# A change to a kernel

A Trainium2 kernel in raw Bass. Each change is traced through the code before it is run; then its result is given, and at the end why.

## The inputs

From the reference program:

~~~python
D_MODEL = 1024
BATCH = 1
SEQ = 256
DEPTH = 2
CHUNK = 64
Q_BLOCK = 128
HEAD_DIM = 64
NEG_INF = -1e30
LN_EPS = 1e-5
RMS_EPS = 1e-6
MLA_HEADS = 8
MLA_Q_RANK = 384
MLA_KV_RANK = 256
MLA_NOPE = 64
MLA_ROPE = 32
MLA_V = 64
ROPE_THETA = 10000.0
SWA_HEADS = 8
SWA_KV_HEADS = 2
SWA_WINDOW = 128
SWA_LEFT_CHUNKS = SWA_WINDOW // CHUNK
FOX_HEADS = 8
CK_HEADS = 8
CK_LEFT_CHUNKS = 8
REL_MAX = 256
REL_TABLE = REL_MAX + CHUNK
D_FF = -(-8 * D_MODEL // (3 * 256)) * 256
DEEPNORM_ALPHA = (2 * DEPTH) ** 0.25
DEEPNORM_BETA = (8 * DEPTH) ** -0.25
AB_SPLITS = (MLA_Q_RANK, MLA_KV_RANK, MLA_ROPE, SWA_HEADS * HEAD_DIM, SWA_KV_HEADS * HEAD_DIM, SWA_KV_HEADS * HEAD_DIM)
CD_SPLITS = (FOX_HEADS * HEAD_DIM,) * 3 + (FOX_HEADS,) + (CK_HEADS * HEAD_DIM,) * 3
AB_MIX = MLA_HEADS * MLA_V + SWA_HEADS * HEAD_DIM
CD_MIX = (FOX_HEADS + CK_HEADS) * HEAD_DIM
DEPTH_2 = 1
HEAD_DIM_2 = 128
MOBA_HEADS = 6
MOBA_BLOCK = 256
MOBA_TOPK = 3
MOBA_QCHUNK = 32
GMLP_GROUPS = 6
def setup_inputs(seed=0):
    out = dict(first_inputs(seed))
    for name, value in second_inputs(seed + 1).items():
        if name != "x":
            out[name + "_2"] = value
    return out
def setup_inputs(seed=0):
    import zlib
    import numpy as np
    out = dict(_drawn_inputs(seed))
    spreads = {}
    factors = {'ab_q_norm': 8.0,
     'ab_kv_norm': 8.0,
     'ab_sinks': 8.0,
     'cd_rel_bias': 7.386,
     'mem_norm_g_2': 8.0,
     'gmlp_ln_g_2': 5.837,
     'b_spatial_2': 4.113}
    for name, (base, spread) in spreads.items():
        noise = np.random.default_rng([zlib.crc32(name.encode()), seed]).standard_normal(out[name].shape)
        drawn = base * np.exp(spread * noise) if base else spread * noise
        out[name] = jnp.asarray(drawn.astype(out[name].dtype))
    for name, factor in factors.items():
        out[name] = (out[name] * factor).astype(out[name].dtype)
    return out
~~~

## The kernel

This version passes the check below. Parts that the changes do not touch are left out, as marked.

~~~python
from collections import namedtuple
from contextlib import ExitStack
import numpy as np
import concourse.bass as bass
from concourse import mybir
F32 = mybir.dt.float32
F32R = mybir.dt.float32r
ACT = mybir.ActivationFunctionType
ALU = mybir.AluOpType
P = 128
TT = 2
S = TT * P
D = 1024
CH = 64
MASKED = -1e30
HALF_D = D // 2
MLA_H, MLA_NOPE, MLA_ROPE, MLA_V = 8, 64, 32, 64
MLA_D = MLA_NOPE + MLA_ROPE
Q_RANK, KV_RANK = 384, 256
SWA_H, SWA_KV, HD = 8, 2, 64
# ... lines 21 to 30 left out
NS = 4
# ... lines 32 to 55 left out
    plan, at = {}, 0
# ... lines 57 to 68 left out
def plan_slots():
    owner, slots, previous = {}, [], []
    base, extra = tuple(range(NS)), tuple(range(NS, WS))
    for g in GEMMS.values():
        chunks = g.steps * g.kc // g.kp
        for n in range(chunks):
# ... lines 75 to 85 left out
            owner[s] = g.c0 + n
    return slots, previous
W_SLOT, FREED_BY = plan_slots()
def plan_stages():
    stages, uses, previous, owner, count = [], [], [], {}, {}
    for g in GEMMS.values():
        for n in range(g.steps * g.kc // g.kp):
            apart = g.name[:2] == "up" and n < TAIL
            s = NS + n if apart else min(range(NS), key=lambda m: owner.get(m, -1))
            stages.append(s)
            previous.append(owner.get(s, -1))
            owner[s] = g.c0 + n
# ... lines 98 to 101 left out
LEAD = NS
# ... lines 103 to 115 left out
def last_user(h):
    first = h - h % 2 if paired(h) else h
    return max([m for m in range(first) if qk_buffer(m) == qk_buffer(h)], default=-1)
# ... lines 119 to 126 left out
def build_program(nc, d, out):
    with ExitStack() as ctx:
        def sb(name, shape, dt=F32):
            return ctx.enter_context(nc.sbuf_tensor(name, shape, dt))
        def sem(name):
            return ctx.enter_context(nc.semaphore(name))
        stage = sb("stage", [P, NS, SLOT])
        base_hi = sb("base_hi", [P, NS, SLOT], F32R)
        base_lo = sb("base_lo", [P, NS, SLOT], F32R)
        xt_hi = sb("xt_hi", [P, 8, S], F32R)
        xt_lo = sb("xt_lo", [P, 8, S], F32R)
        ht_at = nc.sbuf_base
        ht_hi = sb("ht_hi", [P, 22, S], F32R)
        ht_lo = sb("ht_lo", [P, 22, S], F32R)
        late_at = ht_at + 4 * 14 * S
        late_stage = [nc.alloc_sbuf_tensor_at(f"late_stage{n}", [P, 2, SLOT], F32, offset=late_at + n * 4 * 22 * S)
                      for n in range(2)]
        fox_table = nc.alloc_sbuf_tensor_at("fox_table", [P, FOX_H, 384], F32, offset=ht_at + 4 * (22 + 8) * S)
        fox_rows = nc.dram_tensor("fox_rows", [FOX_H, S], F32, kind="Internal").ap()
        x = sb("x", [P, TT, D])
        arena_at = nc.sbuf_base
        arena = sb("arena", [P, ARENA])
        extra_hi = nc.alloc_sbuf_tensor_at("extra_hi", [P, NS, SLOT], F32R, offset=arena_at + 4 * EXTRA)
        extra_lo = nc.alloc_sbuf_tensor_at("extra_lo", [P, NS, SLOT], F32R, offset=arena_at + 4 * (EXTRA + NS * SLOT))
        ident = sb("ident", [P, P])
        masks = sb("masks", [P, 2, 384])
        no_mask = sb("no_mask", [P, 256])
# ... lines 154 to 156 left out
        ln_par = sb("ln_par", [P, 2, D])
        row_g = sb("row_g", [P, D])
        rope = sb("rope", [P, 4, TT, 16])
# ... lines 160 to 163 left out
        cum_k = sb("cum_k", [P, S])
# ... lines 165 to 169 left out
        psum = ctx.enter_context(nc.psum_tensor("psum", [P, 8, 512], F32))
        TURN_BANKS = {"cq": (2, 3), "ckv": (2, 3), "o0a": (0, 1), "o1a": (0, 1)}
        QK_BANK, LOGIT_BANK, PT_BANK, O_BANK = 4, 5, 6, 7
        def turn_bank(name, g):
            return psum[:, TURN_BANKS.get(name, (4, 5))[g % 2], :]
        def turn_parts(name, tiles):
            kc, g0 = TURNS[name]
            per = -(-kc // 4)
            return [(g0 + t * per + q, t, 4 * q, min(4, kc - 4 * q)) for t in tiles for q in range(per)]
        staged = [sem(f"staged{s}") for s in range(2 * NS)]
# ... lines 180 to 192 left out
        constants_set = sem("constants_set")
        mla_ready, moba_ready = sem("mla_ready"), sem("moba_ready")
        f_abs, f_ln, log_f_ready, cum_ready, cum_copied = (sem("f_abs"), sem("f_ln"), sem("log_f_ready"),
                                                           sem("cum_ready"), sem("cum_copied"))
        rel_ready, wsp_ready = sem("rel_ready"), sem("wsp_ready")
        fox_stored, fox_spread, fox_masked = sem("fox_stored"), sem("fox_spread"), sem("fox_masked")
# ... lines 199 to 205 stand in the diff
        def cols(at, width):
            return arena[:, at:at + width]
        def region(at, width):
            return arena[:, at:at + TT * width].rearrange("p (t n) -> p t n", t=TT)
        mem_x, o0 = region(O0, D), region(O0, D)
        mem_k, mem_v = region(MEM_K, CW), region(MEM_V, CW)
        proj0, q0, proj1, o1 = region(PROJ0, AB_W), region(Q0, MLA_H * MLA_D), region(PROJ1, CD_W), region(O1, D)
        k0 = arena[:, K0:K0 + TT * MLA_H * MLA_D].rearrange("p (t h n) -> p t h n", t=TT, h=MLA_H)
        v0 = arena[:, V0:V0 + TT * MLA_H * MLA_V].rearrange("p (t h n) -> p t h n", t=TT, h=MLA_H)
        gains = cols(V0, Q_RANK + KV_RANK)
        table = arena[:, TAB:TAB + 8 * 384].rearrange("p (h n) -> p h n", h=8)
        cum_tri = region(CUM, S)
# ... lines 218 to 221 left out
        a2_out = lambda t: a2[:, t, 0:D]
        y2 = region(A2 + 2 * D, D)
# ... lines 224 to 233 left out
        def head_of(h):
# ... lines 235 to 240 left out
            if h < 16:
                h -= 8
                return Head(MLA_D, MLA_D ** -0.5, cut(q0, h * MLA_D, MLA_D), lambda t: k0[:, t, h, :],
                            lambda t: v0[:, t, h, :], masks[:, 0, :], False, cut(o0, SWA_H * HD + h * MLA_V, MLA_V),
# ... lines 245 to 254 left out
            if h < 38:
                h -= 32
                return Head(HD2, HD2 ** -0.5, cut(a2, h * HD2, HD2), cut(a2, AW + h * HD2, HD2),
                            cut(a2, 2 * AW + h * HD2, HD2), masks[:, 1, :], False, cut(a2, h * HD2, HD2),
# ... lines 259 to 269 left out
        def keys0(hd):
            return S if hd.full else P
        def w_hi(c, at, n):
            s = W_SLOT[c]
            return base_hi[:, s, at:at + n] if s < NS else extra_hi[:, s - NS, at:at + n]
        def w_lo(c, at, n):
            s = W_SLOT[c]
            return base_lo[:, s, at:at + n] if s < NS else extra_lo[:, s - NS, at:at + n]
        def stage_of(c, w):
            s = STAGE[c]
            return stage[:, s, 0:w] if s < NS else late_stage[s // 2 % 2][:, s % 2, 0:w]
        def read(name, steps):
            u = GEMMS[name].u0 + steps - 1
            return acc_free[u % 2], TT * (u // 2 + 1)
# ... lines 284 to 293 stand in the diff
                    sp.wait_ge(lo_done, STAGE_LAST[c] + 1)
                sp.dma_start(stage_of(c, WIDTH[c]), d["w_" + g.name][n]).then_inc(staged[STAGE[c]], 16)
            for g in GEMMS.values():
                if g.name[:2] == "up":
                    users = GEMMS["ukv" if g.name == "up0" else "down0"]
                    sp.wait_ge(chunk_used, users.c0 + users.steps * users.kc // users.kp)
                if g.name == "up1":
# ... lines 301 to 308 stand in the diff
                    sp.wait_ge(rms_done, 9 + 2 * t + j)
                    sp.dma_start(out[t * P:(t + 1) * P, cut], a2_out(t)[:, cut]).then_inc(stored, 16)
            sp.wait_ge(stored, 16 * 2 * TT)
        @block.gpsimd
        def _(pool):
            def load(name, dst, src):
                pool.dma_start(dst, src).then_inc(loaded[name], 16)
            def row(src, n):
                return bass.AP(tensor=src.tensor, offset=src.offset, ap=[[0, P], [1, n]])
            pool.memset(no_mask[:, :], 0.0).then_inc(constants_set, 1)
            pool.wait_ge(hi_done, 2)
            load("mem_g", row_g[:, :], row(d["mem_norm_g"], D))
            load("mem", mem_x, d["mem"].rearrange("(t p) n -> p t n", t=TT))
            load("gains", gains, row(d["gains"], Q_RANK + KV_RANK))
            load("heads", head_par[:, :, :].rearrange("p a h -> p (a h)"), row(d["head_par"], 16))
            pool.wait_ge(hi_done, 2 * NS)
            load("swa", table, d["swa"])
            load("rope", rope[:, :, :, :], d["rope"])
            pool.wait_ge(hi_done, 3 * NS)
            load("masks", masks[:, :, :], d["masks"])
            load("ln0", ln_par[:, :, :].rearrange("p a n -> p (a n)"),
                 bass.AP(tensor=d["ln"].tensor, offset=0, ap=[[0, P], [1, 2 * D]]))
# ... lines 331 to 333 left out
            pool.wait_ge(loaded["wsp"], 16)
# ... lines 335 to 338 left out
            for h in range(0, CK_H, 2):
                if h:
                    pool.wait_ge(pool_step, h)
                for at, keys in ((0, P), (P, S)):
                    load("rel", probs_t[:, :, at:at + keys],
                         bass.AP(tensor=rel.tensor, offset=h * REL_PITCH, ap=[[1, P], [REL_PITCH, 2], [1, keys]]))
                pool.wait_ge(loaded["rel"], 16 * (h + 2))
                for at, keys in ((0, P), (P, S)):
# ... lines 347 to 351 left out
            pool.memset(table[0:CH, :, P + S - CH:P + S], MASKED).then_inc(rel_ready, 1)
            def spread_decay():
# ... lines 354 to 356 left out
                for n in range(2):
                    pool.dma_start(fox_table[:, 4 * n:4 * n + 4, P:P + S],
                                   bass.AP(tensor=fox_rows.tensor, offset=4 * n * S, ap=[[0, P], [S, 4], [1, S]])
                                   ).then_inc(fox_spread, 16)
                for n in range(2):
                    heads = slice(4 * n, 4 * n + 4)
                    pool.wait_ge(fox_spread, 32)
                    for to, at in ((0, P), (2 * P, 2 * P)):
                        pool.affine_select(out=fox_table[:, heads, to:to + P], in_=fox_table[:, heads, at:at + P],
                                           compare_op=ALU.is_ge, fill=MASKED, base=0, pattern=[[0, 4], [-1, P]],
                                           channel_multiplier=1).then_inc(fox_masked, 1)
            for k in range(1, 4):
# ... lines 369 to 371 left out
                load(f"ln{k}", ln_par[:, :, :].rearrange("p a n -> p (a n)"),
                     bass.AP(tensor=d["ln"].tensor, offset=2 * D * k, ap=[[0, P], [1, 2 * D]]))
# ... lines 374 to 378 left out
            load("final_g", row_g[:, :], row(d["final_g"], D))
        @block.tensor
        def _(pe):
            def turn(name, src, ready, tiles=range(TT)):
                for part in turn_parts(name, tiles):
                    turn_part(part, name, src, ready)
            def turn_tile(name, src, t, ready, count):
                for q, part in enumerate(turn_parts(name, [t])):
                    turn_part(part, name, tile_of(src), [(ready, count + q)])
            def turn_part(part, name, src, ready):
                g, t, k0, w = part
                for s, v in ready:
                    pe.wait_ge(s, v)
                if g >= 2:
                    pe.wait_ge(turn_lo, g - 1)
# ... lines 394 to 400 stand in the diff
                for tiles in passes:
                    if second:
                        second(tiles[0])
                    if u >= 2:
                        pe.wait_ge(acc_free[pair], 2 * (u // 2) - (tiles == (0,)))
# ... lines 406 to 411 stand in the diff
                            for t in tiles:
                                turn_of = turned_by is not None and j == 0 and turned_at(turned_by, t, k)
                                acc = psum[:, 2 * pair + t, 0:g.n]
                                ah, al = hi[:, k0 + k, t * P:(t + 1) * P], lo[:, k0 + k, t * P:(t + 1) * P]
                                pe.wait_ge(hi_done, c + 1)
                                if turn_of:
                                    pe.wait_ge(turn_hi, turn_of)
                                pe.matmul(acc, ah, wh, start=(k == 0), stop=False)
                                pe.wait_ge(lo_done, c + 1)
                                pe.matmul(acc, ah, wl, start=False, stop=False)
                                if turn_of:
                                    pe.wait_ge(turn_lo, turn_of)
                                last = pe.matmul(acc, al, wh, start=False, stop=(k == g.kc - 1))
                        if tiles[-1] == 1:
# ... lines 426 to 435 stand in the diff
                if second is None:
                    pe.wait_ge(acc_free[g.u0 % 2], 2 * (g.u0 // 2))
                if isinstance(turned_by, tuple):
                    pe.wait_ge(turn_lo, turned_at(turned_by, 1, 0))
                spans = [(0, head)] if head else []
                spans += [(k, k + 1) for k in range(head, g.kc - TAIL)]
                if g.kc - TAIL >= head:
                    spans.append((g.kc - TAIL, g.kc))
                def products(k, t, halves):
                    c = g.c0 + k
                    turn_of = turned_at(turned_by, t, k)
                    ah, al = hi[:, k0 + k, t * P:(t + 1) * P], lo[:, k0 + k, t * P:(t + 1) * P]
                    for a, w in ((ah, w_hi), (ah, w_lo), (al, w_hi)):
# ... lines 449 to 455 left out
                        for half in halves:
                            summed = k == g.kc - 1 and a is al
                            last = pe.matmul(psum[:, 2 * ((g.u0 + half) % 2) + t, :], a, w(c, half * 512, 512),
# ... lines 459 to 462 left out
                for first, end in spans:
                    if first == 0 and apart:
# ... lines 465 to 470 left out
                        if between and 0 in between:
                            between[0]()
                        continue
                    for t in range(TT):
                        if t == 0 and first == 0 and not head:
# ... lines 476 to 482 left out
                        if first == 0 and second is not None:
                            second(t)
# ... lines 485 to 487 left out
                        at_end = end - first == TAIL and end == g.kc and (first_turn or t == 1 and g.c0 + end == CHUNKS)
                        for halves in ([0], [1]) if at_end else ([0, 1],):
                            for k in range(first, end):
                                last = products(k, t, halves)
                                if t == 1 and halves[-1] == 1:
                                    last.then_inc(chunk_used, 1)
                                    if between and k in between:
                                        between[k]()
                                    if first_turn and k == end - 3:
                                        first_turn()
            def first_steps(name, turn_name, norm, between):
# ... lines 499 to 503 left out
                def operands(j, t, k):
                    return (psum[:, 2 * ((g.u0 + j) % 2) + t, 0:g.n], g.c0 + j * cps + k // g.kp, k % g.kp * g.n,
                            xt_hi[:, k, t * P:(t + 1) * P], xt_lo[:, k, t * P:(t + 1) * P])
# ... lines 507 to 517 left out
                def by_lo(j, t, m):
# ... lines 519 to 522 left out
                    if t == 1:
                        last.then_inc(chunk_used, 1)
                        if between and j * cps + m in between:
                            between[j * cps + m]()
                first, last = turn_parts(turn_name, [0])
                turn_part(last, turn_name, tile_of(x), [(x_ready, 4 * norm + 2)])
# ... lines 529 to 535 left out
                first, last = turn_parts(turn_name, [1])
                turn_part(first, turn_name, tile_of(x), [(x_ready, 4 * norm + 3)])
                turn_part(last, turn_name, tile_of(x), [(x_ready, 4 * norm + 4)])
# ... lines 539 to 548 left out
            def up(layer):
# ... lines 550 to 552 left out
                def turn_step(j):
# ... lines 554 to 556 left out
                    for k in range(2):
                        for t in range(TT):
                            last = pe.transpose(turn_bank(name, g0 + j)[:, (k * TT + t) * P:(k * TT + t + 1) * P],
                                                h_tile[:, j % 2, t, k * P:(k + 1) * P], ident[:, :])
                    last.then_inc(turned, 1)
                first_steps(g.name, f"f{layer}", 2 * layer, {cps + 1: lambda: turn_step(0)})
                for j in range(2, g.steps):
                    step(g, j, xt_hi, xt_lo, 0, None, {j * cps + 1: lambda: turn_step(j - 1)})
                return lambda: turn_step(g.steps - 1)
            def slot(stream, s):
                lo_h, hi_h = STREAMS[stream]
                h = lo_h + s
                if lo_h <= h < hi_h and not (paired(h) and h % 2):
# ... lines 570 to 580 left out
                    for n, src in enumerate(to_turn(h)):
                        last = pe.transpose(psum[0:src.shape[-1], QK_BANK, n * P:(n + 1) * P], src, ident[:, :])
                    last.then_inc(qk_turned, 1)
                h = lo_h + s - 3
                if lo_h <= h < hi_h:
# ... lines 586 to 592 left out
                    for t in range(TT):
                        kts = range(TT) if hd.full or t else range(1)
                        for kt in kts:
                            n = (kt * TT + t) if hd.full else (t + kt)
                            last = pe.matmul(psum[:, O_BANK, t * dv:(t + 1) * dv],
# ... lines 598 to 601 left out
                if lo_h <= h < hi_h:
# ... lines 603 to 608 left out
                    for n, (kt, t) in enumerate(pairs):
                        at = t * n0 + kt * P
                        last = pe.transpose(psum[:, PT_BANK, n * P:(n + 1) * P], probs[:, h % 2, at:at + P],
                                            ident[:, :])
                    last.then_inc(p_turned, 1)
                h = lo_h + s - 1
                if lo_h <= h < hi_h:
# ... lines 616 to 620 left out
                    for t in range(TT):
                        nk = S if t else n0
                        acc = psum[:, LOGIT_BANK, t * n0:t * n0 + nk]
                        p0, b = (h % 2 * HD if paired(h) else 0), qk_buffer(h)
                        last = pe.matmul(acc, qk_t[p0:p0 + hd.dim, b, t * P:(t + 1) * P],
                                         qk_t[p0:p0 + hd.dim, b, S:S + nk], start=True, stop=True)
                    last.then_inc(logits_ready, 1)
# ... lines 628 to 646 stand in the diff
            gemm("mem_k", ht_hi, ht_lo, 0, None, {n: slots("l0", 7 + n) for n in range(4)})
            def first_results(name, src, heads, free):
                pe.wait_ge(*free)
                turn(name, tile_of(src), [(head_done, heads)])
            gemm("mem_v", ht_hi, ht_lo, 0, None,
                 {0: slots("l0", 11), 1: lambda: [slot("l0", 12), first_results("o0a", o0, 8, read("mem_k", 1))],
                  2: slots("l0", 13), 3: slots("l0", 14)})
            def first_part(name, k):
                part = turn_parts(name, [0])[0]
                return lambda: turn_part(part, name, tile_of(x), [(x_ready, 4 * k + 1)])
            def last_results(name, src, stream, s):
                slots(stream, *s)()
                turn(name, tile_of(src, 4 * P), [(head_done, STREAMS[stream][1])])
            wide("ab_out", xt_hi, xt_lo, ("o0a", "o0b"),
                 between={0: slots("l0", 15), 1: slots("l0", 16), 2: slots("l0", 17),
                          3: lambda: last_results("o0b", o0, "l0", [18])}, first_turn=first_part("f0", 0))
            wide("down0", ht_hi, ht_lo, "h0", between={1: up(0)}, first_turn=first_part("x1", 1))
            def cumulate():
                pe.wait_ge(log_f_ready, 1)
                pe.wait_ge(loaded["cum"], 16)
                for t in range(TT):
                    last = pe.matmul(psum[0:FOX_H, O_BANK, 0:S], log_f[:, 3, t, :], cum_tri[:, t, :],
                                     start=(t == 0), stop=(t == TT - 1))
                last.then_inc(cum_ready, 1)
            first_steps("cd_in", "x1", 1, {7: lambda: [heads_banks("o1a"), cumulate()]})
            gemm("cd_in", xt_hi, xt_lo, 0, None,
                 {**{n: slots("l1", s) for n, s in L1_SLOTS.items()},
                  24: lambda: first_results("o1a", o1, 24, read("cd_in", 6))}, first=2)
            wide("cd_out", ht_hi, ht_lo, ("o1a", "o1b"),
                 between={0: slots("l1", 14), 1: slots("l1", 15), 2: slots("l1", 16),
                          3: lambda: last_results("o1b", o1, "l1", [17, 18])}, first_turn=first_part("f1", 2))
            wide("down1", ht_hi, ht_lo, "h1", between={1: up(1)}, first_turn=first_part("x2", 3))
            first_steps("in_a", "x2", 3, None)
            gemm("in_a", xt_hi, xt_lo, first=2)
# ... lines 681 to 685 left out
            gemm("in_b", xt_hi, xt_lo, 0, None, {2: moba_first, **{2 + s: slots("moba", s) for s in range(1, 9)}})
            gemm("in_b_end", xt_hi, xt_lo)
            def mix(groups):
                for g in groups:
# ... lines 690 to 694 left out
                    pe.matmul(psum[:, PT_BANK + g % 2, 0:S].rearrange("p (t n) -> p t n", t=TT), wsp[:, g, :],
                              b2[:, :, BW + g * P:BW + (g + 1) * P], start=True, stop=True).then_inc(mixed, 1)
            gemm("in_c", xt_hi, xt_lo, 0, None,
                 {0: lambda: turn("a", tile_of(a2), [(head_done, 38)], [0]),
                  1: lambda: turn("a", tile_of(a2), [(head_done, 38)], [1]),
# ... lines 700 to 705 left out
            gemm("gate_a", xt_hi, xt_lo, 0, None, {0: xa_first, **{s: slots("xa", s) for s in range(1, 7)}})
            gemm("branch_a", ht_hi, ht_lo, 0, "a",
                 {0: lambda: turn("b", tile_of(b2), [(gated_b, 6), (head_done, 42)], [0]),
                  1: lambda: turn("b", tile_of(b2), [], [1]),
                  2: lambda: turn("c", tile_of(c2), [(head_done, 42)])})
            gemm("gate_b", xt_hi, xt_lo)
            gemm("branch_b", ht_hi, ht_lo, 6, "b")
            gemm("gate_c", xt_hi, xt_lo)
            wide("branch_c", ht_hi, ht_lo, "c", 12)
            wide("out", xt_hi, xt_lo, "y", head=NS,
                 second=lambda t: turn_tile("y", y2, t, y_ready, 5 + 2 * t))
        @block.scalar
        def _(act):
# ... lines 719 to 729 left out
            def split_to(c):
                while done["chunks"] < min(c, CHUNKS):
                    split_hi(done["chunks"])
                    done["chunks"] += 1
            def gemm(name, evacuate=None, between=None, after=()):
                g = GEMMS[name]
                cps = g.kc // g.kp
                for j in range(g.steps):
                    for n in range(j * cps, (j + 1) * cps):
                        done["due"] = ahead(g.c0 + n)
                        if evacuate is not None and n == (j + 1) * cps - 1:
                            for s, v in after if j == 0 else ():
                                act.wait_ge(s, v)
                            pair = (g.u0 + j) % 2
                            act.wait_ge(chunk_used, g.c0 + n + 1)
                            for t in range(TT):
                                evacuate(j, t, psum[:, 2 * pair + t, :]).then_inc(acc_free[pair], 1)
                        if between and n in between:
                            between[n]()
                        split_to(done["due"])
            def turn(name, hi, k0=0, tiles=range(TT)):
                for part in turn_parts(name, tiles):
                    turn_part(part, name, hi, k0)
            def turn_part(part, name, hi=xt_hi, k0=0):
                g, t, k, w = part
                act.wait_ge(turned, g + 1)
                act.copy(hi[:, k0 + k:k0 + k + w, t * P:(t + 1) * P],
                         turn_bank(name, g)[:, 0:w * P].rearrange("p (k n) -> p k n", k=w)).then_inc(turn_hi, 1)
            def turn_scaled(part, name="x2"):
                g, t, k, w = part
                act.wait_ge(loaded["norm_g"], 16)
                act.wait_ge(turned, g + 1)
                for n in range(w):
                    last = act.activation(xt_hi[:, k + n, t * P:(t + 1) * P], turn_bank(name, g)[:, n * P:(n + 1) * P],
# ... lines 764 to 770 left out
            def wide(name, between=None, beyond=0):
                g = GEMMS[name]
                for k in range(g.kc):
                    done["due"] = min(ahead(g.c0 + k), g.c0 + g.kc + beyond)
                    if between and k in between:
                        between[k]()
                    split_to(done["due"])
            def slot(stream, s):
                lo_h, hi_h = STREAMS[stream]
                h = lo_h + s - 2
                if lo_h <= h < hi_h:
# ... lines 782 to 786 left out
                    act.copy(probs_t[:, h % 2, 0:w], psum[:, PT_BANK, 0:w]).then_inc(p_copied, 1)
                split_to(done["due"])
                h = lo_h + s - 1
                if lo_h <= h < hi_h:
# ... lines 791 to 796 left out
                    for t in range(TT):
                        p = probs[:, h % 2, t * n0:t * n0 + (S if t else n0)]
# ... lines 799 to 803 left out
            def rms(k, src, junk, n, ready, tiles=range(TT)):
                for t in tiles:
# ... lines 806 to 814 left out
            def norm_and_turn(k, name):
                act.preload_act_table(ACT.Sqrt)
                deviation(k, 0)
                turn(name, xt_hi, 0, [0])
                split_to(done["chunks"] + 2)
                deviation(k, 1)
                split_to(done["chunks"] + 2)
                turn(name, xt_hi, 0, [1])
            def copy_to(dst):
                return lambda j, t, acc: act.copy(*dst(j, t, acc))
            def up(layer):
# ... lines 826 to 828 left out
                for j in range(g.steps):
                    for m in range(cps):
                        split_to(ahead(g.c0 + j * cps + m))
                        if m == 1 and j:
                            turn_hidden(layer, j - 1, ht_hi[:, 2 * j - 2:2 * j, :])
                    pair = (g.u0 + j) % 2
                    act.wait_ge(chunk_used, g.c0 + (j + 1) * cps)
                    for t in range(TT):
                        act.activation(u_tile[:, j % 2, t, :], psum[:, 2 * pair + t, 0:256], ACT.Silu
                                       ).then_inc(silu_ready, 1)
# ... lines 839 to 845 stand in the diff
                act.wait_ge(constants_set, 3)
                rms(0, lambda t: mem_x[:, t, :], arena[:, Q0:Q0 + D], D, [(loaded["mem"], 16)])
            def low_rank_norms():
                rms(1, lambda t: proj0[:, t, 0:Q_RANK], arena[:, K0:K0 + Q_RANK], Q_RANK, [read("ab_in", 2)])
                rms(2, lambda t: proj0[:, t, Q_RANK:Q_RANK + KV_RANK], arena[:, K0:K0 + KV_RANK], KV_RANK, [])
            def first_slot():
                act.wait_ge(loaded["heads"], 16)
                slot("l0", 0)
            gemm("ab_in", copy_to(lambda j, t, acc: (proj0[:, t, j * 480:(j + 1) * 480], acc[:, 0:480])),
                 {4: memory_norm, 7: lambda: [turn("mem", ht_hi, 0, [0]), low_rank_norms()],
                  8: lambda: turn("mem", ht_hi, 0, [1]),
# ... lines 857 to 860 left out
            def split_kv(j, t, acc):
                kv = acc.rearrange("p (h n) -> p h n", h=4)
                settle(act.copy(k0[:, t, 4 * j:4 * j + 4, 0:MLA_NOPE], kv[:, :, 0:MLA_NOPE]))
# ... lines 864 to 867 left out
            gemm("mem_v", copy_to(lambda j, t, acc: (mem_v[:, t, :], acc)),
                 {0: slots("l0", 11), 1: lambda: [slot("l0", 12), turn("o0a", xt_hi)],
                  2: slots("l0", 13), 3: slots("l0", 14)})
            wide("ab_out", {0: slots("l0", 15), 1: slots("l0", 16), 2: slots("l0", 17),
                            3: lambda: [slot("l0", 18), turn("o0b", xt_hi, 4)]}, TAIL)
# ... lines 873 to 875 left out
            norm_and_turn(1, "x1")
# ... lines 877 to 890 left out
            for part in turn_parts("x2", [0]):
                turn_scaled(part)
            h_junk = probs[:, :, :].rearrange("p b n -> p (b n)")
            rms(3, lambda t: x[:, t, :], h_junk, D, lambda t: [(x_ready, 14 + 2 * t)], [0])
            split_to(done["chunks"] + 2)
            deviation(3, 1)
            split_to(done["chunks"] + 2)
            for part in turn_parts("x2", [1]):
                turn_scaled(part)
            rms(3, lambda t: x[:, t, :], h_junk, D, lambda t: [(x_ready, 14 + 2 * t)], [1])
# ... lines 901 to 929 left out
            split_to(end + NS - 1)
            turn("y", xt_hi, 0, [0])
            split_to(end + NS)
            turn("y", xt_hi, 0, [1])
            wide("out")
            act.preload_act_table(ACT.Sqrt)
            for t in range(TT):
# ... lines 937 to 941 left out
                act.activation(rms_st[:, 4, 1, t:t + 1], rms_st[:, 4, 0, t:t + 1], ACT.Sqrt, scale=1.0 / D,
                               bias=eps[:, 1:2]).then_inc(rms_sd, 1)
        @block.vector
        def _(dve):
# ... lines 946 to 955 left out
            def split_to(c):
                while done["chunks"] < min(c, CHUNKS):
                    split_lo(done["chunks"])
                    done["chunks"] += 1
            def gemm(name, evacuate=None, between=None):
                g = GEMMS[name]
                cps = g.kc // g.kp
                for j in range(g.steps):
                    for n in range(j * cps, (j + 1) * cps):
                        if evacuate is not None and n == (j + 1) * cps - 1:
                            u = g.u0 + j
                            dve.wait_ge(chunk_used, g.c0 + n + 1)
                            for t in range(TT):
                                evacuate(j, t, psum[:, 2 * (u % 2) + t, 0:g.n], acc_free[u % 2],
                                         2 * (u // 2) + t + 1)
                        if between and n in between:
                            between[n]()
                        split_to(ahead(g.c0 + n))
            def turn(name, hi, lo, k0=0, tiles=range(TT)):
                for part in turn_parts(name, tiles):
                    turn_part(part, hi, lo, k0, name)
            def turn_part(part, hi, lo, k0, name):
                g, t, k, w = part
                dst = (slice(None), slice(k0 + k, k0 + k + w), slice(t * P, (t + 1) * P))
                dve.wait_ge(turn_hi, g + 1)
                if name == "x2":
                    for n in range(w):
                        dst = (slice(None), k + n, slice(t * P, (t + 1) * P))
                        last = dve.scalar_tensor_tensor(lo[dst], turn_bank(name, g)[:, n * P:(n + 1) * P],
                                                        norm_g[:, k + n:k + n + 1], hi[dst].bitcast(F32),
                                                        ALU.mult, ALU.subtract)
                    last.then_inc(turn_lo, 1)
                    return
                dve.tensor_tensor(lo[dst], turn_bank(name, g)[:, 0:w * P].rearrange("p (k n) -> p k n", k=w),
                                  hi[dst].bitcast(F32), ALU.subtract).then_inc(turn_lo, 1)
# ... lines 991 to 996 left out
            def wide(name, between=None, beyond=0):
                g = GEMMS[name]
                for k in range(g.kc):
                    if between and k in between:
                        between[k]()
                    split_to(min(ahead(g.c0 + k), g.c0 + g.kc + beyond))
            def halves(name, t, evacuate, which=range(2)):
                g = GEMMS[name]
                for j in which:
                    if (t, j) == (1, 1):
                        dve.wait_ge(chunk_used, g.c0 + g.kc)
# ... lines 1008 to 1010 left out
                    evacuate(j, t, psum[:, 2 * (u % 2) + t, :], acc_free[u % 2], 2 * (u // 2) + t + 1)
            def slot(stream, s):
                lo_h, hi_h = STREAMS[stream]
                h = lo_h + s
                if lo_h <= h < hi_h and not (paired(h) and h % 2):
# ... lines 1016 to 1019 left out
                    dve.tensor_copy(qk_t[0:dim, qk_buffer(h), :], psum[0:dim, QK_BANK, :]).then_inc(qk_copied, 1)
                h = lo_h + s - 3
                if lo_h <= h < hi_h:
# ... lines 1023 to 1025 left out
                    for t in range(TT):
                        o, r = psum[:, O_BANK, t * dv:(t + 1) * dv], soft[:, h % 4, 4, t:t + 1]
                        if hd.gate is None:
                            last = dve.tensor_scalar(hd.out(t), o, r, None, ALU.mult)
                        else:
                            last = dve.scalar_tensor_tensor(hd.out(t), o, r, hd.gate(t), ALU.mult, ALU.mult)
# ... lines 1032 to 1041 left out
                if lo_h <= h < hi_h:
# ... lines 1043 to 1051 left out
                    for t in range(TT):
                        at, nk = t * n0, S if t else n0
                        added = no_mask[:, 0:nk] if hd.mask is None else hd.mask[:, at:at + nk]
                        last = dve.tensor_tensor_reduce(probs[:, h % 2, at:at + nk], psum[:, LOGIT_BANK, at:at + nk],
# ... lines 1056 to 1066 left out
            def rms(k, src, dst, gain, tiles=range(TT)):
                for t in tiles:
# ... lines 1069 to 1077 left out
            def deviate(k, t, m, gain, first=True):
                r = ln_st[:, k, 30 + t:31 + t]
                if first:
# ... lines 1081 to 1092 left out
            def norm_tile(k, t):
                dve.wait_ge(loaded[f"ln{k}"], 16)
# ... lines 1095 to 1104 left out
            def norm_and_turn(k, projection, name):
# ... lines 1106 to 1110 left out
                first, last = turn_parts(name, [0])
                turn_part(first, xt_hi, xt_lo, 0, name)
                sum_half(k, projection, 1, 0)
                turn_part(last, xt_hi, xt_lo, 0, name)
                split_to(g.c0 + g.kc + TAIL)
# ... lines 1116 to 1118 left out
                turn(name, xt_hi, xt_lo, 0, [1])
# ... lines 1120 to 1126 left out
            def angles(n, heads):
                return view(rope[:, n, :, :], 0, [[16, TT], [0, heads], [1, 16]])
            def up(layer):
# ... lines 1130 to 1132 left out
                for j in range(g.steps):
                    for m in range(cps):
                        split_to(ahead(g.c0 + j * cps + m))
                        if m == 1 and j:
                            turn_hidden(layer, j - 1, slice(2 * j - 2, 2 * j))
                    pair = (g.u0 + j) % 2
                    for t in range(TT):
                        dve.wait_ge(silu_ready, silus + 2 * j + t + 1)
                        dve.tensor_tensor(h_tile[:, j % 2, t, :], u_tile[:, j % 2, t, :],
                                          psum[:, 2 * pair + t, 256:512], ALU.mult).then_inc(acc_free[pair], 1)
            def down(layer):
# ... lines 1144 to 1150 stand in the diff
                dve.wait_ge(loaded["mem_g"], 16)
                rms(0, lambda t: mem_x[:, t, :], lambda t: mem_x[:, t, :], row_g[:, :])
            def copy_key(g):
                dve.wait_ge(*read("ab_in", 2 + g))
                at = SWA_AT + g * SWA_GROUP
                dve.tensor_copy(twice_k[:, :, g, :].rearrange("p t (a n) -> p t a n", a=2),
                                view(proj0[:, 0, at:at + HD], 0, [[AB_W, TT], [0, 2], [1, HD]])
                                ).then_inc(key_twice, 1)
            def first_slot():
                dve.wait_ge(loaded["swa"], 16)
                dve.wait_ge(loaded["heads"], 16)
                slot("l0", 0)
            def low_rank_norms():
                dve.wait_ge(loaded["gains"], 16)
                rms(1, lambda t: proj0[:, t, 0:Q_RANK], lambda t: proj0[:, t, 0:Q_RANK], gains[:, 0:Q_RANK])
                rms(2, lambda t: proj0[:, t, Q_RANK:Q_RANK + KV_RANK], lambda t: proj0[:, t, Q_RANK:Q_RANK + KV_RANK],
                    gains[:, Q_RANK:])
            def mla_keys():
                dve.wait_ge(loaded["rope"], 16)
# ... lines 1170 to 1173 left out
                settle(dve.tensor_copy(k0[:, :, :, MLA_NOPE:],
                                       view(proj0[:, 0, Q_RANK + KV_RANK:SWA_AT], 0,
                                            [[AB_W, TT], [0, MLA_H], [1, MLA_ROPE]])))
            gemm("ab_in", None, {4: memory_norm, 7: lambda: [turn("mem", ht_hi, ht_lo, 0, [0]), low_rank_norms()],
                                 8: lambda: turn("mem", ht_hi, ht_lo, 0, [1]),
# ... lines 1179 to 1191 left out
            dve.wait_ge(loaded["masks"], 16)
            gemm("mem_k", None, {n: slots("l0", 7 + n) for n in range(4)})
            gemm("mem_v", None, {0: slots("l0", 11), 1: lambda: [slot("l0", 12), turn("o0a", xt_hi, xt_lo)],
                                 2: slots("l0", 13), 3: slots("l0", 14)})
            wide("ab_out", {0: slots("l0", 15), 1: slots("l0", 16), 2: slots("l0", 17),
                            3: lambda: [slot("l0", 18), turn("o0b", xt_hi, xt_lo, 4)]}, 2)
# ... lines 1198 to 1200 left out
            norm_and_turn(1, "down0", "x1")
# ... lines 1202 to 1212 left out
            def copy_cumulated():
                dve.wait_ge(cum_ready, 1)
                dve.tensor_copy(cum_k[0:FOX_H, :], psum[0:FOX_H, O_BANK, 0:S]).then_inc(cum_copied, 1)
# ... lines 1216 to 1230 left out
            first, last = turn_parts("x2", [0])
            turn_part(first, xt_hi, xt_lo, 0, "x2")
            sum_half(3, "down1", 1, 0)
            turn_part(last, xt_hi, xt_lo, 0, "x2")
# ... lines 1235 to 1238 left out
            for part in turn_parts("x2", [1]):
                turn_part(part, xt_hi, xt_lo, 0, "x2")
# ... lines 1241 to 1258 left out
            def gmlp_norm():
                dve.wait_ge(loaded["gmlp_g"], 16)
# ... lines 1261 to 1266 left out
            def gate_b(groups):
                dve.wait_ge(*read("in_b_end", 1))
                for g in groups:
                    dve.wait_ge(mixed, g + 1)
                    u = b2[:, :, g * P:(g + 1) * P]
                    acc = psum[:, PT_BANK + g % 2, 0:S].rearrange("p (t n) -> p t n", t=TT)
# ... lines 1273 to 1307 left out
            dve.wait_ge(loaded["final_g"], 16)
# ... lines 1309 to 1323 left out
def shape_constants():
# ... lines 1325 to 1328 left out
    def tiles(m):
        return np.concatenate([m[0:P, 0:P], m[P:S, :]], 1)
    slopes = np.exp2(-8.0 * np.arange(1, SWA_H + 1) / SWA_H)
    swa = np.stack([tiles(np.where(window < 0, MASKED, -s * np.abs(q - k) * HD ** 0.5)) for s in slopes], 1)
# ... lines 1333 to 1336 left out
    c = {"ident": np.eye(P), "masks": np.stack([tiles(by_chunk), tiles(causal)], 1), "swa": swa,
         "rope": np.stack(angles(10000.0, MLA_ROPE) + angles(500000.0, 2 * ROT2), 1),
         "cum": np.where(q <= k, -HD ** 0.5, 0.0).reshape(TT, P, S).transpose(1, 0, 2),
         "sel": np.repeat(np.eye(FOX_H), P, 1)}
    return {n: np.ascontiguousarray(a, dtype=np.float32) for n, a in c.items()}
def kernel(**inputs):
# ... lines 1343 to 1371 left out
    arrays.update(
        x=a["x"][0], mem=a["mem_2"][0], mem_norm_g=a["mem_norm_g_2"][0], norm_g=a["norm_g_2"][0].reshape(8, P).T,
        final_g=a["final_norm_g_2"], gmlp_g=a["gmlp_ln_g_2"][0],
        gains=np.concatenate([a["ab_q_norm"][0], a["ab_kv_norm"][0]]),
# ... lines 1376 to 1386 left out
~~~

## The check

Each version is built for the chip and then run in the instruction-level simulator with its race detector on. The run must end, and the outputs must be finite and agree with the reference within bounds. A version can fail by a data race, a semaphore race, a deadlock, NaN or inf, wrong values, a read of memory that it has not written, or a refusal by the build. The simulator fills memory that was never written with NaN and refuses most reads of bytes that still belong to an earlier tile.

## Change 1, to the kernel above

~~~diff
--- before.py
+++ after.py
@@ -199,7 +199,7 @@
         key_twice = sem("key_twice")
         vn_ready, mixed, gated_b = sem("vn_ready"), sem("mixed"), sem("gated_b")
         y_ready, stored, final_sum = sem("y_ready"), sem("stored"), sem("final_sum")
-        loads = ["x0", "x1", "ident", "mem_g", "mem", "gains", "rope", "swa", "masks", "heads", "ln0", "ln1", "ln2",
+        loads = ["x0", "x0b", "x1", "ident", "mem_g", "mem", "gains", "rope", "swa", "masks", "heads", "ln0", "ln1", "ln2",
                  "ln3",
                  "rel", "cum", "norm_g", "gmlp_g", "final_g", "wsp", "bsp"]
         loaded = {n: sem(f"loaded_{n}") for n in loads}
@@ -284,10 +284,10 @@
         block = ctx.enter_context(nc.Block())
         @block.sync
         def _(sp):
-            def load_x(t):
-                sp.dma_start(x[:, t, :], d["x"][t * P:(t + 1) * P, :]).then_inc(loaded[f"x{t}"], 16)
-            load_x(0)
+            def load_x(t, at, n, name):
+                sp.dma_start(x[:, t, at:at + n], d["x"][t * P:(t + 1) * P, at:at + n]).then_inc(loaded[name], 16)
             sp.dma_start(ident[:, :], d["ident"]).then_inc(loaded["ident"], 16)
+            load_x(0, 0, HALF_D, "x0")
             def load_chunk(g, n):
                 c = g.c0 + n
                 if STAGE_LAST[c] >= 0:
@@ -301,8 +301,10 @@
                     sp.wait_ge(max_ready, 24)
                 for n in range(g.steps * g.kc // g.kp):
                     load_chunk(g, n)
-                    if g.c0 + n == 1:
-                        load_x(1)
+                    if g.c0 + n == 0:
+                        load_x(0, HALF_D, HALF_D, "x0b")
+                    if g.c0 + n == NS - 1:
+                        load_x(1, 0, D, "x1")
             for t in range(TT):
                 for j in range(2):
                     cut = slice(j * 512, (j + 1) * 512)
@@ -394,7 +396,7 @@
                 for k in range(w):
                     last = pe.transpose(turn_bank(name, g)[:, k * P:(k + 1) * P], src(k0 + k, t), ident[:, :])
                 last.then_inc(turned, 1)
-            def step(g, j, hi, lo, k0=0, turned_by=None, between=None, second=None):
+            def step(g, j, hi, lo, k0=0, turned_by=None, between=None, second=None, late_part=None):
                 u, cps = g.u0 + j, g.kc // g.kp
                 pair = u % 2
                 passes = [(t,) for t in range(TT)] if second else [tuple(range(TT))]
@@ -406,6 +408,8 @@
                     for m in range(cps):
                         n = j * cps + m
                         c = g.c0 + n
+                        if late_part and tiles[0] == 0 and m == 1:
+                            late_part()
                         for kk in range(g.kp):
                             k = m * g.kp + kk
                             wh, wl = w_hi(c, kk * g.n, g.n), w_lo(c, kk * g.n, g.n)
@@ -426,10 +430,11 @@
                             last.then_inc(chunk_used, 1)
                             if between and n in between:
                                 between[n]()
-            def gemm(name, hi, lo, k0=0, turned_by=None, between=None, second=None, first=0):
+            def gemm(name, hi, lo, k0=0, turned_by=None, between=None, second=None, first=0, late_part=None):
                 g = GEMMS[name]
                 for j in range(first, g.steps):
-                    step(g, j, hi, lo, k0, turned_by, between, second=second if j == 0 else None)
+                    step(g, j, hi, lo, k0, turned_by, between, second=second if j == 0 else None,
+                         late_part=late_part if j == 0 else None)
             def wide(name, hi, lo, turned_by, k0=0, between=None, head=0, second=None, first_turn=None):
                 g = GEMMS[name]
                 apart = not head and g.kc > TAIL
@@ -628,19 +633,33 @@
             def slots(stream, *numbers):
                 return lambda: [slot(stream, s) for s in numbers]
             tile_of = lambda m, at=0: (lambda k, t: m[:, t, at + k * P:at + (k + 1) * P])
+            pe.wait_ge(constants_set, 3)
+            for _ in range(3):
+                pe.matmul(psum[:, O_BANK, 0:S], no_mask[:, 0:P], no_mask[:, :], start=True, stop=True)
             pe.wait_ge(loaded["ident"], 16)
             def heads_banks(name):
                 pe.wait_ge(turn_lo, TURNS[name][1])
             def turn_queries():
                 pe.wait_ge(*read("ab_in", 2))
                 turn("cq", tile_of(proj0), [(rms_done, 4)])
+            def keep_busy(n):
+                for _ in range(n):
+                    pe.matmul(psum[:, O_BANK, 0:S], no_mask[:, 0:P], no_mask[:, :], start=True, stop=True)
+            def first_input(t):
+                if t == 1:
+                    turn("x0", tile_of(x), [(loaded["x1"], 16)], [1])
+                    return
+                turn_part(turn_parts("x0", [0])[0], "x0", tile_of(x), [(loaded["x0"], 16)])
+                keep_busy(2)
+            def second_input():
+                turn_part(turn_parts("x0", [0])[1], "x0", tile_of(x), [(loaded["x0b"], 16)])
             gemm("ab_in", xt_hi, xt_lo, 0, "x0",
                  {7: lambda: turn("mem", tile_of(mem_x), [(rms_done, 1)], [0]),
                   8: lambda: turn("mem", tile_of(mem_x), [(rms_done, 2)], [1]),
                   9: turn_queries,
                   10: lambda: [heads_banks("cq"), slot("l0", 0), turn("ckv", tile_of(proj0, Q_RANK), [(rms_done, 6)])],
                   11: slots("l0", 1)},
-                 second=lambda t: turn("x0", tile_of(x), [(loaded[f"x{t}"], 16)], [t]))
+                 second=first_input, late_part=second_input)
             pe.wait_ge(turn_lo, turned_at("ckv", 1, 1))
             gemm("uq", ht_hi, ht_lo, 8, "cq", {n: slots("l0", 2 + n) for n in range(3)})
             gemm("ukv", ht_hi, ht_lo, 11, "ckv", {n: slots("l0", 5 + n) for n in range(2)})
@@ -839,7 +858,10 @@
             def down(layer):
                 wide(f"down{layer}", {1: lambda: turn_hidden(layer, 10, ht_hi[:, 20:22, :])}, TAIL)
             act.preload_act_table(ACT.Sqrt)
-            turn("x0", xt_hi, 0, [0])
+            first, last = turn_parts("x0", [0])
+            turn_part(first, "x0")
+            split_to(1)
+            turn_part(last, "x0")
             split_to(NS)
             turn("x0", xt_hi, 0, [1])
             def memory_norm():
@@ -1144,7 +1166,10 @@
                 wide(f"down{layer}", {1: lambda: turn_hidden(layer, 10, slice(20, 22))}, TAIL)
             dve.memset(eps[:, 0:1], LN_EPS).then_inc(constants_set, 1)
             dve.memset(eps[:, 1:2], RMS_EPS).then_inc(constants_set, 1)
-            turn("x0", xt_hi, xt_lo, 0, [0])
+            first, last = turn_parts("x0", [0])
+            turn_part(first, xt_hi, xt_lo, 0, "x0")
+            split_to(1)
+            turn_part(last, xt_hi, xt_lo, 0, "x0")
             split_to(NS)
             turn("x0", xt_hi, xt_lo, 0, [1])
             def memory_norm():
~~~

### Trace

1. The hunks in order.
   - `loads` gains `"x0b"`, so one more semaphore, `loaded_x0b`.
   - The sync block issues `ident` first, then `x[:, 0, 0:512]` on `x0`.
   - In the load loop, `x0b` (`x[:, 0, 512:1024]`) follows chunk 0, and `x1` (`x[:, 1, :]`) follows chunk 3 instead of chunk 1.
   - `step` and `gemm` on the tensor queue gain `late_part`, called in the t=0 pass before m=1.
   - The tensor block waits `constants_set` for 3, then runs three matmuls into PSUM bank 7 (`O_BANK`). `first_input` turns part 0 and adds two such matmuls; `second_input` turns part 1.
   - The scalar block turns part 0, splits chunk 0, turns part 1.
   - The vector block does the same.

2. Shapes of `ab_in`. `AB_SPLITS` sums to 384+256+32+512+128+128 = 1440, and the evacuation uses 480 columns a step, so there are 3 steps. D=1024 gives kc=8. The `between` keys run to 11 and `read("ab_in", 2)` is used at key 9, which fits 4 chunks a step, so kp=2. With `per = -(-kc // 4)` = 2, the x0 parts are: g=0 (t0, k 0–3), g=1 (t0, k 4–7), g=2 and g=3 (t1). The banks by `g % 2` are 4, 5, 4, 5.

3. Does each transpose read only loaded bytes? Part 0 uses `tile_of(x)` for k 0–3, which is columns 0–511, the range of `load_x(0, 0, HALF_D, "x0")` with HALF_D=512. It waits `(loaded["x0"], 16)`. Part 1 reads columns 512–1023 and waits `(loaded["x0b"], 16)`. Tile 1 waits `(loaded["x1"], 16)`, a full-row load. Each semaphore gets one DMA of 16, so no wait can be filled by another transfer. The Trainium skill's page on DMA states that the full 16 means all data landed. The two halves are disjoint columns, so their completion order is immaterial.

4. Does the load loop issue each transfer once and without blocking? Chunks 0–3 are the first uses of stages 0–3, so `STAGE_LAST` is -1 and no wait stands before them. `x0b` goes out after chunk 0, `x1` after chunk 3. `g.c0 + n` takes each value once. Chunk 4 is the first that waits, on `lo_done >= 1`, and `x1` is already queued by then. The sync queue cannot hold back anything the first pass needs.

5. Could `late_part` come too late and close a cycle? First trip, t=0, m=0, k=0,1: the tensor queue waits `hi_done >= 1`, `turn_hi`, `lo_done >= 1`, `turn_lo`.
   - Scalar: part 0 (waits `turned >= 1`, issued by `first_input`), gives `turn_hi`=1; `split_to(1)` gives `hi_done`=1; then it waits `turned >= 2`.
   - Vector: part 0 (`turn_hi >= 1`) gives `turn_lo`=1; `split_to(1)` gives `lo_done`=1; then it waits `turn_hi >= 2`.
   - Tensor: all four waits of m=0 are thus met before either engine needs part 1. It then reaches m=1, calls `second_input`, and `turned` becomes 2.
   
   The extra `split_to(1)` is exactly what prevents the cycle: m=0 needs chunk 0 in both splits before part 1 exists.

6. Does some wait at m=0 ask for the second part? `turned_at` is left out, so its formula is not visible. Its callers give it k, and `first_steps` turns the first and last part separately; a per-part count is what the k argument serves. With such a count, k=0–3 ask for 1 and k=4–7 for 2. At m=2, k=4, part 1 has already been issued two products earlier. This closes on the printed signature, with the formula itself unseen.

7. The rest of the first pass. m=1 waits `hi_done >= 2`. Scalar, after part 1, runs `split_to(NS)`, giving chunks 1–3; vector likewise. Then the t=1 pass calls `first_input(1)`. g=2 waits `turn_lo >= 1` and g=3 waits `turn_lo >= 2`, both reached. Scalar and vector then turn tile 1. Part 1 itself has g=1, so `if g >= 2` skips the bank wait, and bank 5 was unused. `late_part` is guarded by `tiles[0] == 0` and given only for j == 0, so it runs once. The counts stay 1, 2, 3, 4 on `turned`, `turn_hi` and `turn_lo`, in the same order as g.

8. Is bank 4 overwritten under a reader at g=2? The vector engine reads bank 4 after `turn_hi`, which follows the scalar copy, and then increments `turn_lo`. So `turn_lo >= 1` covers both readers. g=3 is covered by 2 in the same way.

9. The filler matmuls. Operands: `no_mask[:, 0:P]` is [128,128], `no_mask[:, :]` is [128,256], both F32 in SBUF; output `psum[:, O_BANK, 0:S]` is 256 fp32, 1024 bytes in bank 7. That fits one bank, and F32 matmul operands are legal. Who writes `no_mask`? `pool.memset(no_mask[:, :], 0.0).then_inc(constants_set, 1)`, over the whole tensor, and the two vector memsets of `eps` bring the sum to 3. All three are required for 3, so the order of the two engines does not matter, and the printed increments number exactly three. None of these memsets follows a printed wait, so the tensor queue is released.

10. Could bank 7 collide? Turns of x0 use banks 4 and 5, accumulators 0–3. The readers of `O_BANK` are the slot code of the vector engine and `copy_cumulated`, both after later tensor writes whose completion they wait for. The filler matmuls are earlier on the tensor queue, and the Trainium skill's page on PSUM states that matmuls start and complete in program order. Fillers use `start=True, stop=True` with finite zeros, so they leave no open group. The bits they set matter only for a later matmul without `start`. The first `O_BANK` product's flags are partly left out; if it starts with `start=True`, as `cumulate` does, it clears them, and even otherwise the data added would be zero.

11. Later readers of `x`. Vector residual code may read `x[:, 0, 512:]`, and hidden lines may wait only on `loaded["x0"]`. Order still holds: tensor waits `x0b`, increments `turned`; scalar waits that, increments `turn_hi`; vector waits `turn_hi >= 2` in its own `turn_part(last, ...)` long before any residual.

12. Call signatures. Scalar `turn_part(first, "x0")` uses defaults `hi=xt_hi, k0=0`. Vector `turn_part(first, xt_hi, xt_lo, 0, "x0")` matches `(part, hi, lo, k0, name)`. The call in `up` passes seven positional arguments to `step`, leaving `late_part=None`. The pool's waits `hi_done` 2 and 2*NS stay reachable. SBUF is unchanged.

13. Weighing. The riskiest new access is the reordered part 1 of x0, with m=0 running before it exists; `split_to(1)` on both splitting engines, together with `late_part` before m=1, closes it. The filler writes to bank 7 are covered by queue order. What remains is the unseen `turned_at`. The forecast is a pass.

Verdict before the run: it passes the check (chance of passing: 90 in 100).

### Result

The version passed the check.

## Why change 1 passed

A near version failed with a semaphore race:

~~~text
SemaphoreRace: PE (I-747) waits for semaphore $155 loaded_x0 >= 16, which can be met by SP (I-58) (incremented it to 16) and also by SP (I-60) (incremented it to 32): on hardware the wait may pass after either.
~~~

From that version to this one:

~~~diff
--- before.py
+++ after.py
@@ -200,5 +200,5 @@
         vn_ready, mixed, gated_b = sem("vn_ready"), sem("mixed"), sem("gated_b")
         y_ready, stored, final_sum = sem("y_ready"), sem("stored"), sem("final_sum")
-        loads = ["x0", "x1", "ident", "mem_g", "mem", "gains", "rope", "swa", "masks", "heads", "ln0", "ln1", "ln2",
+        loads = ["x0", "x0b", "x1", "ident", "mem_g", "mem", "gains", "rope", "swa", "masks", "heads", "ln0", "ln1", "ln2",
                  "ln3",
                  "rel", "cum", "norm_g", "gmlp_g", "final_g", "wsp", "bsp"]
@@ -285,8 +285,8 @@
         @block.sync
         def _(sp):
-            def load_x(t, at, n):
-                sp.dma_start(x[:, t, at:at + n], d["x"][t * P:(t + 1) * P, at:at + n]).then_inc(loaded[f"x{t}"], 16)
+            def load_x(t, at, n, name):
+                sp.dma_start(x[:, t, at:at + n], d["x"][t * P:(t + 1) * P, at:at + n]).then_inc(loaded[name], 16)
             sp.dma_start(ident[:, :], d["ident"]).then_inc(loaded["ident"], 16)
-            load_x(0, 0, HALF_D)
+            load_x(0, 0, HALF_D, "x0")
             def load_chunk(g, n):
                 c = g.c0 + n
@@ -303,7 +303,7 @@
                     load_chunk(g, n)
                     if g.c0 + n == 0:
-                        load_x(0, HALF_D, HALF_D)
+                        load_x(0, HALF_D, HALF_D, "x0b")
                     if g.c0 + n == NS - 1:
-                        load_x(1, 0, D)
+                        load_x(1, 0, D, "x1")
             for t in range(TT):
                 for j in range(2):
@@ -653,5 +653,5 @@
                 keep_busy(2)
             def second_input():
-                turn_part(turn_parts("x0", [0])[1], "x0", tile_of(x), [(loaded["x0"], 32)])
+                turn_part(turn_parts("x0", [0])[1], "x0", tile_of(x), [(loaded["x0b"], 16)])
             gemm("ab_in", xt_hi, xt_lo, 0, "x0",
                  {7: lambda: turn("mem", tile_of(mem_x), [(rms_done, 1)], [0]),
~~~

The load of tile 0 of `x` is now two transfers, and the tensor queue turns the first half while the second may still be in flight. The place that could most easily break is the wait before each half. It holds because each half has its own semaphore: `load_x(0, 0, HALF_D, "x0")` is met by `[(loaded["x0"], 16)]`, and `load_x(0, HALF_D, HALF_D, "x0b")` by `[(loaded["x0b"], 16)]`, with `"x0b"` added to `loads`.

The near version put both halves on `loaded[f"x{t}"]` and waited for 16, then 32. Its message says that PE's wait for `loaded_x0 >= 16` can be met by SP (I-58), which brings it to 16, and also by SP (I-60), which brings it to 32. I-58 and I-60 are likely the two half loads.

The rule comes from the message and from the Trainium skill's DMA page: a transfer's engines finish independently, so with two transfers in flight on one semaphore, increments of the second can fill the count for the first. The first transpose could then read columns that have not landed. That is not run on a chip. The other new order, m=0 before part 1, is served by `split_to(1)` on the scalar and vector queues and by `late_part` before m=1.

The trace in hindsight. The forecast was right. Step 3 decided it: one DMA of 16 per semaphore, "so no wait can be filled by another transfer". Step 5 closed the possible cycle with `split_to(1)`.

Step 10 is false in part: the slot code and `copy_cumulated` are not the only readers of bank 7. `mix` writes `psum[:, PT_BANK + g % 2, 0:S]` and `gate_b` reads it, and with `PT_BANK` 6 this is bank 7 for odd g. The conclusion stands, since `mix` comes later on the tensor queue with `start=True` and `gate_b` waits for `mixed`. 

Step 6 rested on the unprinted `turned_at`, and steps 10 and 11 partly on left-out lines. The result settles, for the simulator only, that m=0 does not wait for part 1 in a cycle and that neither bank 7 nor the later use of `x` fails the check.

To carry over. When one load is split into two transfers that may be in flight together, check that each has its own semaphore or that nothing waits for the partial count. Also check that work moved ahead of the second part needs nothing that is produced after it.
